# Gated attention, pooling and memory-attention layer followed by a PEER expert layer

A Trainium2 kernel in raw Bass, and a series of changes to it. Each change is traced through the code, then its result is given.

SP streams 347 weight chunks through four `raw` slots. ACT copies each chunk into `w_hi`, Pool subtracts to form `w_lo`, and PE multiplies in three passes that accumulate in eight PSUM banks. ACT and DVE drain the banks for the window, pooling and memory branches, merge them through the gates in `sg` into `part`, `mg_hi` and `mg_lo`, and later build expert activations and gates that SP stores to `a_rows` and `g_rows`. In the last stage SP reloads those rows into four slots of `a_in` and `g_in`, DVE multiplies them, ACT and DVE split the product into `wT_hi` and `wT_lo`, and PE sums it against the remaining chunks. Counting semaphores such as `lo_ready`, `chunk_used`, `weighted` and `merged_lo` order the engines, and DVE also waits on its own instructions.

## The inputs

The reference program's inputs, by name, type and shape:

~~~text
x: float32 [1, 512, 1024]
mem: float32 [1, 256, 1024]
positions: int32 [1, 512]
norm1_g: float32 [1, 1024]
mem_norm_g: float32 [1, 1024]
w_in: float32 [1, 1024, 5376]
w_pool: float32 [1, 4, 128, 128]
pool_scale: float32 [1, 512]
attn_sinks: float32 [1, 16]
w_mem_kv: float32 [1, 1024, 1024]
w_branch_pool: float32 [1, 512, 1024]
w_branch_swa: float32 [1, 1024, 1024]
w_branch_mem: float32 [1, 512, 1024]
w_out: float32 [1, 1024, 1024]
norm2_g: float32 [1, 1024]
peer_w_q: float32 [1, 1024, 2048]
peer_sub_keys: float32 [1, 8, 2, 128, 128]
peer_u: float32 [1, 16384, 1024]
peer_v: float32 [1, 16384, 1024]
final_norm_g: float32 [1024]
~~~

## The kernel

This version passes the check below. Parts that the changes do not touch are left out, as marked.

~~~python
import math
from contextlib import ExitStack
import concourse.bass as bass
import numpy as np
from concourse import mybir
T, D, P = 512, 1024, 128
TT, KC = T // P, D // P
M = 256
MT = M // P
HEAD, WINDOW = 64, 128
POOL_WINDOWS = (2, 4, 8, 16)
PAD = max(POOL_WINDOWS)
PEER_H, TOPK, NKEYS = 8, 16, 128
HK = PEER_H * TOPK
NEXP = NKEYS * NKEYS
NI = NEXP // P
NEG = -1e30
BELOW = -3.0e38
EPS = 1e-6
S_KM, S_VM, S_K, S_V, S_POOL = 0, 4, 8, 10, 11
S_Q, S_QM, S_GATE = 15, 23, 27
GATE_CHUNKS = 5
S_OUT = S_GATE + GATE_CHUNKS * KC
S_PQ = S_OUT + KC
S_U = S_PQ + 2 * PEER_H
S_EV = S_U + NI
CHUNKS = S_EV + NI
RAW = 4
Q_ORDER = [q // 2 + 4 * (q % 2) for q in range(8)]
R_KM, R_K, R_POOL, R_Q, R_QM, R_PQ, R_U = 0, 4, 6, 10, 18, 22, 38
I_PLAIN = 64
TOK_I = T // (NI - I_PLAIN)
STAGE_T = 64
SMALLS = 7
AHEAD = 6
def build(nc, dram, out):
    f32, f32r, bf16, u32, i32 = (mybir.dt.float32, mybir.dt.float32r, mybir.dt.bfloat16,
                                 mybir.dt.uint32, mybir.dt.int32)
    ACT, ALU, AX = mybir.ActivationFunctionType, mybir.AluOpType, mybir.AxisListType
    with ExitStack() as ctx:
        arena_size = 207 * 1024
        arena = ctx.enter_context(nc.sbuf_tensor("arena", [P, arena_size], mybir.dt.uint8))
# ... lines 43 to 45 left out
            def __init__(self, at):
                self.at = at
            def __call__(self, name, shape, dt=f32):
                t = nc.alloc_sbuf_tensor_at(name, [P] + list(shape), dt, offset=arena_at + self.at)
                size = int(np.prod(shape)) * (2 if dt == bf16 else 4)
                self.at += (size + 31) // 32 * 32
                assert self.at <= arena_size, (name, self.at)
                return t
# ... lines 54 to 71 left out
        rstd = keep("rstd", [8])
        mx = keep("mx", [8])
        mcap = keep("mcap", [8])
        negm = keep("negm", [8])
        sdiff = keep("sdiff", [8])
        sexp = keep("sexp", [8])
        rsum = keep("rsum", [8])
# ... lines 79 to 94 left out
        sinT = a("sinT", [T])
        mask = a("mask", [2, 2 * WINDOW])
        kdup = a("kdup", [2, WINDOW + T])
        vdup = a("vdup", [2, TT + 1, P])
        kmT = a("kmT", [4, M])
        vm = a("vm", [MT, T])
        qr = a("qr", [2, T])
        swp = a("swp", [T])
        prob = a("prob", [TT, 2, 2 * WINDOW])
        probT = a("probT", [2, T])
        g = Place(y.at)
# ... lines 106 to 117 left out
        IF = r("IF", [TT, HK])
        JF = r("JF", [TT, HK])
        FV = r("FV", [TT, HK])
        IT = r("IT", [T])
        JT = r("JT", [T])
        GT = r("GT", [T])
# ... lines 124 to 153 left out
        bank = [ctx.enter_context(nc.psum_tensor(f"bank{b}", [P, 512], f32)) for b in range(8)]
        def sem(name):
            return ctx.enter_context(nc.semaphore(name))
        raw_loaded = [sem(f"raw_loaded{i}") for i in range(RAW)]
        hi_ready, lo_ready, chunk_used = sem("hi_ready"), sem("lo_ready"), sem("chunk_used")
        proj_read = sem("proj_read")
# ... lines 160 to 177 left out
        gated, branch_read = sem("gated"), sem("branch_read")
        merged, merged_hi, merged_lo = sem("merged"), sem("merged_hi"), sem("merged_lo")
        x2_ready = sem("x2_ready")
        sub_done, sub_read = sem("sub_done"), sem("sub_read")
# ... lines 182 to 193 left out
            def __init__(self, eng, own):
                self.eng, self.own, self.value, self.made = eng, own, 0, 0
            def __call__(self, ins):
                ins.then_inc(self.own, 1)
                self.value, self.made = self.value + 1, self.made + 1
                self.eng.wait_ge(self.own, self.value)
        @block.sync
        def _(sp):
            stream = dram["stream"]
            a_rows = dram["a"]
            g_rows = dram["g"]
            def load(n, slot, fresh=False):
                if not fresh:
                    sp.wait_ge(lo_ready, n - RAW + 1)
                sp.dma_start(raw[:, slot, :], stream[bass.ds(n, 1), :, :].rearrange("n p c -> p (n c)")
                             ).then_inc(raw_loaded[slot], 16)
            for n in range(RAW):
                load(n, n, fresh=True)
            first_u = S_U + AHEAD
            with sp.Fori(RAW, first_u // RAW * RAW - RAW + 1, RAW) as n0:
                for k in range(RAW):
                    load(n0 + k, k)
            for n in range(first_u // RAW * RAW, first_u):
                load(n, n % RAW)
            def store_a(i, parity):
                sp.wait_ge(proj_read, i + (R_U + 1))
                sp.dma_start(a_rows[bass.ds(i, 1), :, :].rearrange("n p c -> p (n c)"),
                             abuf[:, parity, :]).then_inc(a_stored[parity], 16)
            with sp.Fori(0, I_PLAIN - RAW + 1, RAW) as i0:
                for k in range(RAW):
                    load(i0 + (first_u + k), (first_u + k) % RAW)
                    store_a(i0 + k, k % 2)
            per = STAGE_T // TOK_I
            with sp.Fori(0, T // STAGE_T - 2 + 1, 2) as b0:
                for half in range(2):
                    for k in range(per):
                        at = I_PLAIN + half * per + k
                        load(b0 * per + (first_u + at), (first_u + at) % RAW)
                        store_a(b0 * per + at, at % 2)
                    sp.wait_ge(gate_read, (b0 + (half + 1)) * (2 * per) + 2)
                    sp.dma_start(g_rows[:, :, bass.ds((b0 + half) * STAGE_T, STAGE_T)].rearrange("i j t -> j i t"),
                                 gstage[:, half, :, :]).then_inc(g_stored[half], 16)
            for parity in range(2):
                sp.wait_ge(a_stored[parity], 16 * NI // 2)
                sp.wait_ge(g_stored[parity], 16 * (T // STAGE_T) // 2)
            def reload(i, slot, fresh=False):
                if not fresh:
                    sp.wait_ge(weighted, i - 3)
                sp.dma_start(a_in[:, slot, :], a_rows[bass.ds(i, 1), :, :].rearrange("n p c -> p (n c)")
                             ).then_inc(ag_loaded[slot], 16)
                sp.dma_start(g_in[:, slot, :], g_rows[bass.ds(i, 1), :, :].rearrange("n p c -> p (n c)")
                             ).then_inc(ag_loaded[slot], 16)
            nxt = first_u + NI
            for i in range(4):
                reload(i, i, fresh=True)
                load(nxt + i, (nxt + i) % RAW)
            sp.dma_start(gfin[:, :], dram["gfin"].broadcast_to([P, D])).then_inc(gfin_loaded, 16)
            left = CHUNKS - nxt
            looped = left // 4 * 4
            with sp.Fori(4, looped - 4 + 1, 4) as i0:
                for k in range(4):
                    reload(i0 + k, k)
                    load(i0 + (nxt + k), (nxt + k) % RAW)
            for i in range(looped, NI):
                reload(i, i % 4)
                if i < left:
                    load(nxt + i, (nxt + i) % RAW)
            for t in range(TT):
                sp.wait_ge(final_ready, t + 1)
                sp.dma_start(out[t * P:(t + 1) * P, :], x_sb[:, t, :]).then_inc(out_stored, 16)
            sp.wait_ge(out_stored, 16 * TT)
        @block.gpsimd
        def _(pool):
            step = Steps(pool, pool_step)
            step(pool.memset(ident[:, :], 0.0))
            pool.affine_select(out=ident[:, :], in_=ident[:, :], compare_op=ALU.not_equal, fill=1.0,
                               base=0, pattern=[[-1, P]], channel_multiplier=1).then_inc(consts, 1)
            step(pool.memset(mask[:, :, :], 0.0))
            for f in range(2):
                step(pool.affine_select(out=mask[:, f, :], in_=mask[:, f, :], compare_op=ALU.is_ge, fill=NEG,
                                        base=WINDOW, pattern=[[-1, 2 * WINDOW]], channel_multiplier=1))
                step(pool.affine_select(out=mask[:, f, :], in_=mask[:, f, :], compare_op=ALU.is_ge, fill=NEG,
                                        base=-1, pattern=[[1, 2 * WINDOW]], channel_multiplier=-1))
            step(pool.affine_select(out=mask[:, 0, :], in_=mask[:, 0, :], compare_op=ALU.is_ge, fill=NEG,
                                    base=-WINDOW, pattern=[[1, 2 * WINDOW]], channel_multiplier=0))
            pool.iota(iota_b[:, :], pattern=[[1, NKEYS]], base=0, channel_multiplier=0,
                      allow_small_or_imprecise_dtypes=True)
            pool.iota(iota_k[:, :], pattern=[[1, TOPK]], base=0, channel_multiplier=0,
                      allow_small_or_imprecise_dtypes=True)
            pool.iota(rcnt[:, :, :], pattern=[[0, 4], [1, PAD]], base=1, channel_multiplier=0,
                      allow_small_or_imprecise_dtypes=True).then_inc(consts, 1)
            def low(n, k):
                pool.wait_ge(hi_ready, n + 1)
                pool.tensor_tensor(w_lo[:, k % 2, :], raw[:, k % RAW, :], w_hi[:, k % 2, :].bitcast(f32),
                                   ALU.subtract).then_inc(lo_ready, 1)
            with pool.Fori(0, CHUNKS // RAW * RAW - RAW + 1, RAW) as n0:
                for k in range(RAW):
                    low(n0 + k, k)
            for n in range(CHUNKS // RAW * RAW, CHUNKS):
                low(n, n)
        @block.tensor
        def _(pe):
            passes = ((w_hi, 0), (w_hi, 1), (w_lo, 0))
            def chunk(n):
                pe.wait_ge(lo_ready, n + 1)
            def product(dst, slot, rhs, k0=0, k1=KC, r0=0, used=True):
                for k in range(k0, k1):
                    for wi, (w, low) in enumerate(passes):
                        last = pe.matmul(dst, w[:, slot, k * P:(k + 1) * P], rhs[low][:, r0 + k - k0, :],
                                         start=(k == k0 and wi == 0), stop=(k == k1 - 1 and wi == 2))
                if used:
                    last.then_inc(chunk_used, 1)
                return last
# ... lines 307 to 309 left out
            def project(n, rn, rhs, cols=T, strict=False):
                chunk(n)
                if strict:
                    pe.wait_ge(proj_read, rn)
                elif rn >= 2:
                    pe.wait_ge(proj_read, rn - 1)
                product(bank[rn % 2][:, 0:cols], n % 2, rhs)
# ... lines 317 to 336 left out
            def turn(src, tok_ready, first, base):
                for k in range(KC):
                    if k >= 4 or not first:
                        pe.wait_ge(turned_lo, base + max(k - 3, 0))
                    for t in range(TT):
                        if k == 0:
                            pe.wait_ge(normed, tok_ready + t)
                        last = pe.transpose(bank[4 + k % 4][:, t * P:(t + 1) * P],
                                            src[:, t, k * P:(k + 1) * P], ident[:, :])
                    last.then_inc(turned, 1)
            turn(xn, 2, True, KC)
            pe.wait_ge(turned_lo, 2 * KC)
            for j in range(2):
# ... lines 350 to 358 left out
            def mix(gi):
                pe.wait_ge(pooled, gi + 1)
                if gi >= 2:
                    pe.wait_ge(y_lo, gi - 1)
                if gi < 2:
                    pe.wait_ge(vm_read, 1)
                pe.matmul(bank[2 + gi % 2][:, :], wpool[:, gi, :], ub[:, PAD:], start=True,
                          stop=True).then_inc(mixed, 1)
            for gi in range(4):
                project(S_POOL + gi, R_POOL + gi, hT)
                if gi >= 1:
                    mix(gi - 1)
            project(S_Q, R_Q, hT)
            mix(3)
            for u in range(8):
                kv = u % 2
                pe.wait_ge(rotated, 2 + u + 1)
                if u == 0:
                    pe.wait_ge(y_lo, 4)
                else:
                    pe.wait_ge(y_lo, 4 + u)
                for n in range(TT):
                    for h in range(2):
                        last = pe.matmul(bank[2 + 2 * h + n // 2][:, n % 2 * 2 * WINDOW:(n % 2 + 1) * 2 * WINDOW],
                                         qr[h * HEAD:(h + 1) * HEAD, u % 2, n * P:(n + 1) * P],
                                         kdup[h * HEAD:(h + 1) * HEAD, kv, n * P:n * P + 2 * WINDOW],
                                         start=True, stop=True)
                        if n % 2:
                            last.then_inc(scored, 1)
                project(S_Q + u + 1, R_Q + u + 1, hT)
                if u == 0:
                    pe.wait_ge(v_ready, 1)
                pe.wait_ge(score_read, 4 * (u + 1))
                for n in range(TT + 1):
                    if n < TT:
                        pe.wait_ge(prob_ready, 4 * u + n + 1)
                        if 4 * u + n >= 2:
                            pe.wait_ge(probT_read, 4 * u + n - 1)
                        for h in range(2):
                            for half in range(2):
                                last = pe.transpose(bank[6 + n % 2][:, (2 * h + half) * P:(2 * h + half + 1) * P],
                                                    prob[:, n, h, half * P:(half + 1) * P], ident[:, :])
                        last.then_inc(probT_done, 1)
                    if n >= 1:
                        pe.wait_ge(probT_read, 4 * u + n)
# ... lines 404 to 409 left out
            for u in range(4):
                pe.wait_ge(proj_read, R_QM + u + 1)
                pe.wait_ge(y_lo, 12 + u)
                for n in range(TT):
                    pe.matmul(bank[2 + n][:, 0:M], qr[:, u % 2, n * P:(n + 1) * P], kmT[:, u, :],
                              start=True, stop=True).then_inc(scored, 1)
                if u < 3:
                    project(S_QM + u + 1, R_QM + u + 1, hT)
# ... lines 418 to 434 left out
            pe.wait_ge(y_lo, 16)
            with pe.Fori(0, KC - 2 + 1, 2) as c0:
                for dc in range(2):
                    for b in range(3):
# ... lines 439 to 451 left out
            pe.wait_ge(branch_read, 3 * KC + 3)
            pe.wait_ge(merged_lo, KC)
            def spread_sum(slot, lhs, first, final):
                for t in range(TT):
                    for w, low_l in ((w_hi, 0), (w_lo, 0), (w_hi, 1)):
                        for half in range(2):
                            last = pe.matmul(bank[2 * t + half][:, :], lhs[low_l][:, t * P:(t + 1) * P],
                                             w[:, slot, half * 512:(half + 1) * 512],
                                             start=first and low_l == 0 and w is w_hi, stop=final and low_l == 1)
                last.then_inc(chunk_used, 1)
                return last
# ... lines 463 to 468 left out
            pe.wait_ge(turned_lo, 3 * KC)
            with pe.Fori(0, 2 * PEER_H - 2 + 1, 2) as c0:
                for dc in range(2):
                    n, rn = S_PQ + dc, R_PQ + dc
# ... lines 473 to 475 left out
                for dc in range(2):
                    pe.wait_ge(proj_read, c0 + (R_PQ + dc + 1))
                    pe.wait_ge(sub_read, c0 + (dc + 1))
                    for t in range(TT):
                        last = pe.matmul(bank[2 + dc][:, t * P:(t + 1) * P], qs[:, dc, t * P:(t + 1) * P],
                                         subkeys[:, bass.ds(c0 + dc, 1), :], start=True, stop=True)
                    last.then_inc(sub_done, 1)
            def experts(i0, di):
                n, rn = S_U + di, R_U + di
                chunk(n + i0)
                pe.wait_ge(proj_read, rn - 1 + i0)
                product(bank[rn % 2][:, :], n % 2, hT)
            with pe.Fori(0, I_PLAIN - 2 + 1, 2) as i0:
                for di in range(2):
                    experts(i0, di)
# ... lines 491 to 496 left out
            pe.wait_ge(spread_read, 1)
            with pe.Fori(0, NI - I_PLAIN - 2 + 1, 2) as i0:
                for di in range(2):
                    experts(i0 + I_PLAIN, di)
                    for b in range(2):
# ... lines 502 to 508 left out
                        last.then_inc(gate_mm, 1)
            pe.wait_ge(gate_read, 2 * (NI - I_PLAIN) + 2)
            pe.wait_ge(proj_read, R_U + NI)
            def weigh(i0, di, first=False, final=False):
                n = S_EV + di
                chunk(n + i0)
                pe.wait_ge(weighted_lo, i0 + (di + 1))
                return spread_sum(n % 2, (wT_hi[:, di % 2, :], wT_lo[:, di % 2, :]), first, final)
            for i in range(2):
                weigh(0, i, first=(i == 0))
            with pe.Fori(2, NI - 2 - 2 + 1, 2) as i0:
                for di in range(2):
                    weigh(i0, di)
            for i in range(NI - 2, NI):
                weigh(0, i, final=(i == NI - 1))
        @block.scalar
        def _(act):
# ... lines 526 to 535 left out
            for dst, src in smalls:
                act.dma_start(dst, src).then_inc(small_loaded, 16)
            def split(base, loop=0):
                slot = base % RAW
                act.wait_ge(raw_loaded[slot], loop * (16 // RAW) + (base // RAW + 1) * 16)
                if base >= 2:
                    act.wait_ge(chunk_used, loop + (base - 1))
                act.activation(w_hi[:, base % 2, :], raw[:, slot, :], ACT.Copy).then_inc(hi_ready, 1)
# ... lines 544 to 548 left out
            act.activation(std[:, 0:MT], ssum[:, 0:MT], ACT.Sqrt, scale=1.0 / D,
                           bias=eps[:, :]).then_inc(std_ready, 1)
            split(0)
            split(1)
            act.wait_ge(x_loaded, 16 * TT)
            for t in range(TT):
# ... lines 555 to 566 left out
            for h in range(4):
                act.wait_ge(chunk_used, S_KM + h + 1)
                split(S_KM + h + 2)
                act.activation(kmT[:, h, :], bank[(R_KM + h) % 2][:, 0:M], ACT.Copy).then_inc(proj_read, 1)
            for q in range(4):
                split(S_VM + q + 2)
            for m in range(MT):
                last = act.activation(vm[:, m, :], bank[2 + m][:, :], ACT.Copy)
            last.then_inc(vm_read, 1)
            def turn_high(gain, base):
                for k in range(KC):
                    act.wait_ge(turned, base + k + 1)
                    act.activation(hT_hi[:, k, :], bank[4 + k % 4][:, :], ACT.Copy,
                                   scale=gains[:, gain, k:k + 1]).then_inc(turned_hi, 1)
            turn_high(0, KC)
            def swap(j, rn, n):
                act.wait_ge(chunk_used, n + 1)
                if j >= 1:
                    act.wait_ge(rotated, j)
                for qd in range(4):
                    last = act.activation(swp[32 * qd:32 * qd + 32, :],
                                          bank[rn % 2][32 * (qd ^ 1):32 * (qd ^ 1) + 32, :], ACT.Copy)
                last.then_inc(swapped, 1)
            for j in range(2):
                split(S_K + j + 2)
                swap(j, R_K + j, S_K + j)
            split(S_V + 2)
            act.wait_ge(chunk_used, S_V + 1)
            act.wait_ge(eps_set, 2)
# ... lines 596 to 601 left out
            def mix_high(gi):
                act.wait_ge(mixed, gi + 1)
                act.activation(yT_hi[:, gi, :], bank[2 + gi % 2][:, :], ACT.Copy,
                               scale=pscale[:, gi:gi + 1]).then_inc(y_hi, 1)
            for gi in range(4):
                split(S_POOL + gi + 2)
                if gi >= 1:
                    mix_high(gi - 1)
            split(S_Q + 2)
            swap(2, R_Q, S_Q)
            mix_high(3)
            for u in range(8):
                act.wait_ge(capped, u + 1)
                for n in range(TT):
                    for h in range(2):
                        last = act.activation(prob[:, n, h, :], prob[:, n, h, :], ACT.Exp, scale=HEAD ** -0.5,
                                              bias=negm[:, 2 * n + h:2 * n + h + 1],
                                              accum_out=rsum[:, 2 * n + h:2 * n + h + 1])
                act.activation(sexp[:, :], sdiff[:, :], ACT.Exp).then_inc(expd, 1)
                split(S_Q + u + 3)
                if u < 7:
                    swap(3 + u, R_Q + u + 1, S_Q + u + 1)
# ... lines 624 to 634 left out
            for u in range(4):
# ... lines 636 to 640 left out
                if u < 3:
                    split(S_QM + u + 3)
                    act.wait_ge(chunk_used, S_QM + u + 2)
                    act.activation(qr[:, (u + 1) % 2, :], bank[(R_QM + u + 1) % 2][:, :],
# ... lines 645 to 650 left out
            act.sem_inc(gated, 3)
            with act.Fori(0, KC - 4 + 1, 4) as c0:
                for dc in range(4):
                    for q in range(GATE_CHUNKS):
                        base = S_GATE + GATE_CHUNKS * dc + q
                        split(base + 2, loop=c0 * GATE_CHUNKS)
                        if q == 0:
                            act.wait_ge(branch_read, c0 * 3 + (3 * dc + 3))
# ... lines 659 to 663 left out
            for k in range(KC):
                split(S_OUT + k + 2)
            for t in range(TT):
                act.wait_ge(x2_ready, t + 1)
# ... lines 668 to 671 left out
            turn_high(2, 2 * KC)
            with act.Fori(0, 2 * PEER_H - 4 + 1, 4) as c0:
                for dc in range(4):
                    base = S_PQ + dc
                    act.wait_ge(chunk_used, base + 1 + c0)
                    split(base + 2, loop=c0)
                    act.activation(qs[:, dc % 2, :], bank[(R_PQ + dc) % 2][:, :], ACT.Copy).then_inc(proj_read, 1)
            def gelu(i0, di):
                base = S_U + di
                split(base + 2, loop=i0)
                act.wait_ge(chunk_used, base + 1 + i0)
                if not (isinstance(i0, int) and i0 + di < 2):
                    act.wait_ge(a_stored[di % 2], (i0 + (di - di % 2)) * 8)
                act.activation(abuf[:, di % 2, :], bank[(R_U + di) % 2][:, :],
                               ACT.Gelu_apprx_tanh).then_inc(proj_read, 1)
            for i in range(4):
                gelu(0, i)
            with act.Fori(4, I_PLAIN - 4 + 1, 4) as i0:
                for di in range(4):
                    gelu(i0, di)
            act.wait_ge(shifted, 1)
            act.activation(FV[:, :, :], FV[:, :, :], ACT.Exp).then_inc(exp_final, 1)
            per = STAGE_T // TOK_I
            act.sem_inc(gate_read, 2)
            def gates_out(i0, first=False):
                for half in range(2):
                    if not first:
                        act.wait_ge(g_stored[half], i0 * (8 // per))
                    for k in range(per):
                        di = half * per + k
                        gelu(i0 + I_PLAIN, di)
                        for b in range(2):
                            act.wait_ge(gate_mm, i0 * 2 + (2 * di + b + 1))
                            t0 = k * TOK_I + b * TOK_I // 2
                            act.activation(gstage[:, half, :, t0:t0 + TOK_I // 2].rearrange("p i t -> p t i"),
                                           bank[2 + b][:, :].rearrange("p (t i) -> p t i", i=NKEYS),
                                           ACT.Copy).then_inc(gate_read, 1)
            gates_out(0, first=True)
            with act.Fori(2 * per, NI - I_PLAIN - 2 * per + 1, 2 * per) as i0:
                gates_out(i0)
            def weigh_high(i0, di, more=True):
                act.wait_ge(weighted, i0 + (di + 1))
                act.activation(wT_hi[:, di % 2, :], wf[:, di % 2, :], ACT.Copy).then_inc(weighted_hi, 1)
                if more:
                    split(S_EV + di + 2, loop=i0)
            for i in range(4):
                weigh_high(0, i)
            with act.Fori(4, NI - 4 - 4 + 1, 4) as i0:
                for di in range(4):
                    weigh_high(i0, di)
            for i in range(NI - 4, NI):
                weigh_high(0, i, more=(i < NI - 2))
            for t in range(TT):
                act.wait_ge(x3_ready, t + 1)
                step(act.activation(junk[:, :], x_sb[:, t, :], ACT.Square, accum_out=ssum[:, t:t + 1]))
                act.activation(std[:, t:t + 1], ssum[:, t:t + 1], ACT.Sqrt, scale=1.0 / D,
                               bias=eps[:, :]).then_inc(final_std, 1)
        @block.vector
        def _(dve):
            step = Steps(dve, dve_step)
            dve.memset(eps[:, :], EPS).then_inc(eps_set, 1)
            dve.memset(kdup[:, :, 0:WINDOW], 0.0)
            for buf in (ub, sA, sB):
                dve.memset(buf[:, 0:PAD], 0.0)
            dve.memset(vdup[:, :, 0, :], 0.0).then_inc(eps_set, 1)
            def normalise(dst, src, nt, col, ready):
                dve.wait_ge(std_ready, ready)
                step(dve.reciprocal(rstd[:, col:col + nt], std[:, col:col + nt]))
                for t in range(nt):
                    last = dve.tensor_scalar(dst[:, t, :], src[:, t, :], rstd[:, col + t:col + t + 1], None, ALU.mult)
                    if nt == TT or t == nt - 1:
                        last.then_inc(normed, 1)
            normalise(memn, mem_sb, MT, 0, 1)
# ... lines 745 to 775 left out
            def turn_low(gain, base):
                for k in range(KC):
                    dve.wait_ge(turned_hi, base + k + 1)
                    dve.scalar_tensor_tensor(out=hT_lo[:, k, :], in0=bank[4 + k % 4][:, :],
                                             scalar=gains[:, gain, k:k + 1], in1=hT_hi[:, k, :].bitcast(f32),
                                             op0=ALU.mult, op1=ALU.subtract).then_inc(turned_lo, 1)
            turn_low(0, KC)
            dve.wait_ge(sines, 2)
            def rotate(j, rn, dst):
                dve.wait_ge(swapped, j + 1)
                dve.tensor_tensor(dst, bank[rn % 2][:, :], cosT[:, :], ALU.mult).then_inc(proj_read, 1)
                step(dve.tensor_tensor(swp[:, :], swp[:, :], sinT[:, :], ALU.mult))
                dve.tensor_tensor(dst, dst, swp[:, :], ALU.add).then_inc(rotated, 1)
            for j in range(2):
                rotate(j, R_K + j, kdup[:, j, WINDOW:])
            def window(gi):
                dve.wait_ge(chunk_used, S_POOL + gi + 1)
# ... lines 793 to 810 left out
            def mix_low(gi):
                dve.wait_ge(y_hi, gi + 1)
                dve.scalar_tensor_tensor(out=yT_lo[:, gi, :], in0=bank[2 + gi % 2][:, :],
                                         scalar=pscale[:, gi:gi + 1], in1=yT_hi[:, gi, :].bitcast(f32),
                                         op0=ALU.mult, op1=ALU.subtract).then_inc(y_lo, 1)
            for gi in range(4):
                window(gi)
                if gi >= 1:
                    mix_low(gi - 1)
            rotate(2, R_Q, qr[:, 0, :])
            mix_low(3)
            for u in range(8):
                pair = [b[:, :].rearrange("p (n h) -> p n h", h=2) for b in (mx, mcap, sdiff)]
                if u >= 1:
                    dve.wait_ge(probT_done, 4 * u)
                for b in range(4):
                    j, h = b // 2, b % 2
                    dve.wait_ge(scored, 4 * u + b + 1)
                    seen = mask[:, :, :] if j == 0 else mask[:, 1:2, :].broadcast_to([P, 2, 2 * WINDOW])
                    dve.tensor_tensor(prob[:, 2 * j:2 * j + 2, h, :],
                                      bank[2 + 2 * h + j][:, :].rearrange("p (n k) -> p n k", n=2), seen,
                                      ALU.add).then_inc(score_read, 1)
                    dve.wait_ge(score_read, 4 * u + b + 1)
                    last = dve.reduce_max(pair[0][:, 2 * j:2 * j + 2, h:h + 1], prob[:, 2 * j:2 * j + 2, h, :], AX.X)
                step(last)
                if u >= 1:
                    dve.wait_ge(expd, u)
                snk = sinks[:, 2 * u:2 * u + 2].unsqueeze(1).broadcast_to([P, TT, 2])
                step(dve.scalar_tensor_tensor(out=pair[1], in0=pair[0], scalar=HEAD ** -0.5, in1=snk,
                                              op0=ALU.mult, op1=ALU.max))
                dve.tensor_scalar(negm[:, :], mcap[:, :], -1.0, None, ALU.mult)
                dve.tensor_tensor(pair[2], snk, pair[1], ALU.subtract).then_inc(capped, 1)
                dve.wait_ge(expd, u + 1)
                step(dve.tensor_tensor(den[:, :], rsum[:, :], sexp[:, :], ALU.add))
                step(dve.reciprocal(rinv[:, :], den[:, :]))
                for n in range(TT):
                    for h in range(2):
                        last = dve.tensor_scalar(prob[:, n, h, :], prob[:, n, h, :],
                                                 rinv[:, 2 * n + h:2 * n + h + 1], None, ALU.mult)
                    last.then_inc(prob_ready, 1)
                if u < 7:
                    rotate(3 + u, R_Q + u + 1, qr[:, (u + 1) % 2, :])
                dve.wait_ge(y_hi, 4 + u + 1)
                for h in range(2):
                    rows = slice(h * HEAD, (h + 1) * HEAD)
                    last = dve.tensor_tensor(yT_lo[rows, 8 + u, :], bank[2 + h][rows, :],
                                             yT_hi[rows, 8 + u, :].bitcast(f32), ALU.subtract)
                last.then_inc(y_lo, 1)
            for u in range(4):
                for n in range(TT):
                    dve.wait_ge(scored, 32 + 4 * u + n + 1)
                    last = dve.reduce_max(mx[:, n:n + 1], bank[2 + n][:, 0:M], AX.X)
                step(last)
                dve.wait_ge(probT_done, 32 + 2 * u)
                dve.tensor_scalar(negm[:, 0:TT], mx[:, 0:TT], -(P ** -0.5), None, ALU.mult).then_inc(capped, 1)
                dve.wait_ge(score_read, 32 + 4 * (u + 1))
                step(dve.reciprocal(rinv[:, 0:TT], rsum[:, 0:TT]))
                for n in range(TT):
                    dve.tensor_scalar(prob[:, n, 0, :], prob[:, n, 0, :], rinv[:, n:n + 1], None,
                                      ALU.mult).then_inc(prob_ready, 1)
                dve.wait_ge(y_hi, 12 + u + 1)
                dve.tensor_tensor(yT_lo[:, 4 + u, :], bank[2][:, :], yT_hi[:, 4 + u, :].bitcast(f32),
                                  ALU.subtract).then_inc(y_lo, 1)
            dve.sem_inc(branch_read, 3)
            first_step, per_turn = step.value, 1
            with dve.Fori(0, KC) as c:
                step.value, step.made = c * per_turn + first_step, 0
                dve.wait_ge(gated, c * 3 + 6)
                dve.wait_ge(chunk_used, c * GATE_CHUNKS + (S_GATE + GATE_CHUNKS))
                for q, b in enumerate((3, 5, 4)):
                    dve.tensor_tensor(part[:, q, :], sg[:, q, :], bank[b][:, :], ALU.mult).then_inc(branch_read, 1)
                dve.wait_ge(branch_read, c * 3 + 6)
                step(dve.tensor_tensor(part[:, 1, :], part[:, 1, :], part[:, 2, :], ALU.add))
                dve.tensor_tensor(part[:, 0, :], part[:, 0, :], part[:, 1, :], ALU.add).then_inc(merged, 1)
                dve.wait_ge(merged_hi, c + 1)
                dve.tensor_tensor(mg_lo[:, bass.ds(c, 1), :], part[:, 0:1, :],
                                  mg_hi[:, bass.ds(c, 1), :].bitcast(f32), ALU.subtract).then_inc(merged_lo, 1)
                dve.wait_ge(merged_lo, c + 1)
                assert step.made == per_turn
            step.value = first_step + per_turn * KC
            dve.wait_ge(chunk_used, S_PQ)
            for t in range(TT):
                for half in range(2):
                    cols = slice(half * 512, (half + 1) * 512)
                    last = dve.tensor_tensor(x_sb[:, t, cols], x_sb[:, t, cols], bank[2 * t + half][:, :], ALU.add)
                last.then_inc(x2_ready, 1)
            normalise(x2n, x_sb, TT, 0, 3)
            turn_low(2, 2 * KC)
            dve.sem_inc(sub_read, 2)
            with dve.Fori(0, 2 * PEER_H - 2 + 1, 2) as c0:
                for dc in range(2):
                    dve.wait_ge(sub_done, c0 + (dc + 1))
                    dve.tensor_copy(sc[:, :, bass.ds(c0 + dc, 1), :],
                                    bank[2 + dc][:, :].rearrange("p (t a n) -> p t a n", t=TT, a=1)
                                    ).then_inc(sub_read, 1)
            dve.wait_ge(sub_read, 2 * PEER_H + 2)
            halves = [(h, q) for h in range(PEER_H) for q in range(2)]
            hrow = lambda buf, h: buf[:, h, :]
            s1 = lambda buf, h, q: buf[:, h, q * NKEYS:(q + 1) * NKEYS]
            all2 = "p h (a b) -> p h a b"
            def best(src, spare, vals, inds):
# ... lines 912 to 923 left out
                dve.drain()
            with dve.Fori(0, TT) as t:
                scur4 = scur[:, :, :].rearrange("p h (q n) -> p (h q) n", q=2)
                dve.tensor_copy(scur4.unsqueeze(1), sc[:, bass.ds(t, 1), :, :])
# ... lines 928 to 977 left out
            def one_hots(i0, di, first=False):
                for b in range(2):
                    if not first:
                        dve.wait_ge(gate_mm, i0 * 2 + (2 * di + b - 3))
                    for tk in range(TOK_I // 2):
                        at = b * (TOK_I // 2) + tk
                        col = bass.ds(i0 * TOK_I + (di * TOK_I + at), 1)
                        dve.tensor_scalar(ohJ[:, di, at, :], iota_b[:, :], JT[:, col], None, ALU.is_equal)
                        for q, gate in enumerate((GT, R1, R2)):
                            last = dve.tensor_scalar(ohI[:, di, at, q, :], iota_b[:, :], IT[:, col], gate[:, col],
                                                     ALU.is_equal, ALU.mult)
                    last.then_inc(hot_ready, 1)
            for di in range(2):
                one_hots(0, di, first=True)
            with dve.Fori(2, NI - I_PLAIN - 2 + 1, 2) as i0:
                for di in range(2):
                    one_hots(i0, di)
            def weigh(i0, di, first=False):
                dve.wait_ge(ag_loaded[di], i0 * 8 + 32)
                if not first:
                    dve.wait_ge(chunk_used, i0 + (S_EV + di - 1))
                dve.tensor_tensor(wf[:, di % 2, :], a_in[:, di, :], g_in[:, di, :], ALU.mult).then_inc(weighted, 1)
                dve.wait_ge(weighted_hi, i0 + (di + 1))
                dve.tensor_tensor(wT_lo[:, di % 2, :], wf[:, di % 2, :], wT_hi[:, di % 2, :].bitcast(f32),
                                  ALU.subtract).then_inc(weighted_lo, 1)
            for i in range(4):
                weigh(0, i, first=(i < 2))
            with dve.Fori(4, NI - 4 + 1, 4) as i0:
                for di in range(4):
                    weigh(i0, di)
# ... lines 1008 to 1019 left out
def layout(inputs):
# ... lines 1021 to 1028 left out
    def cols(w, idx):
        w = w[:, idx]
        return w.reshape(-1, P, P).transpose(1, 0, 2).reshape(P, -1)
# ... lines 1032 to 1049 left out
    chunks += [cols(f("peer_w_q")[0], slice(c * P, (c + 1) * P)) for c in range(2 * PEER_H)]
    u = f("peer_u")[0].reshape(NI, P, KC, P).transpose(0, 3, 2, 1).reshape(NI, P, D)
    stream = np.concatenate([np.stack(chunks), u, f("peer_v")[0].reshape(NI, P, D)], axis=0)
    assert stream.shape == (CHUNKS, P, D)
    half = HEAD // 2
# ... lines 1055 to 1068 left out
def kernel(**inputs):
# ... lines 1070 to 1073 left out
    for name, a in layout(inputs).items():
        arrays[name] = np.ascontiguousarray(a)
        dram[name] = nc.dram_tensor(name, arrays[name].shape, mybir.dt.from_np(arrays[name].dtype),
                                    kind="ExternalInput").ap()
    for name in ("a", "g"):
        dram[name] = nc.dram_tensor(name + "_rows", (NI, P, T), mybir.dt.float32, kind="Internal").ap()
    out = nc.dram_tensor("out", (T, D), mybir.dt.float32, kind="ExternalOutput").ap()
# ... lines 1081 to 1084 left out
~~~

## The check

Each version is built for the chip and then run in the instruction-level simulator with its race detector on. The run must end, and the outputs must be finite and agree with the reference within bounds. A version can fail by a data race (a PSUM bank conflict among them), a semaphore race, a deadlock, NaN or inf, wrong values, a read of memory that it has not written, or a refusal by the build. The simulator fills memory that was never written with NaN and refuses most reads of bytes that still belong to an earlier tile.

## Change 1, to the kernel above

~~~diff
--- before.py
+++ after.py
@@ -243,21 +243,21 @@
                              ).then_inc(ag_loaded[slot], 16)
                 sp.dma_start(g_in[:, slot, :], g_rows[bass.ds(i, 1), :, :].rearrange("n p c -> p (n c)")
                              ).then_inc(ag_loaded[slot], 16)
-            nxt = first_u + NI
             for i in range(4):
                 reload(i, i, fresh=True)
-                load(nxt + i, (nxt + i) % RAW)
             sp.dma_start(gfin[:, :], dram["gfin"].broadcast_to([P, D])).then_inc(gfin_loaded, 16)
+            nxt = first_u + NI
             left = CHUNKS - nxt
             looped = left // 4 * 4
-            with sp.Fori(4, looped - 4 + 1, 4) as i0:
+            with sp.Fori(0, looped - 4 + 1, 4) as i0:
                 for k in range(4):
-                    reload(i0 + k, k)
                     load(i0 + (nxt + k), (nxt + k) % RAW)
+                    reload(i0 + (k + 4), k)
             for i in range(looped, NI):
-                reload(i, i % 4)
                 if i < left:
                     load(nxt + i, (nxt + i) % RAW)
+                if i + 4 < NI:
+                    reload(i + 4, i % 4)
             for t in range(TT):
                 sp.wait_ge(final_ready, t + 1)
                 sp.dma_start(out[t * P:(t + 1) * P, :], x_sb[:, t, :]).then_inc(out_stored, 16)
@@ -709,18 +709,18 @@
             gates_out(0, first=True)
             with act.Fori(2 * per, NI - I_PLAIN - 2 * per + 1, 2 * per) as i0:
                 gates_out(i0)
-            def weigh_high(i0, di, more=True):
+            def weigh_high(i0, di):
                 act.wait_ge(weighted, i0 + (di + 1))
                 act.activation(wT_hi[:, di % 2, :], wf[:, di % 2, :], ACT.Copy).then_inc(weighted_hi, 1)
-                if more:
+            weigh_high(0, 0)
+            with act.Fori(0, NI - 4 - 4 + 1, 4) as i0:
+                for di in range(4):
+                    weigh_high(i0, di + 1)
                     split(S_EV + di + 2, loop=i0)
-            for i in range(4):
-                weigh_high(0, i)
-            with act.Fori(4, NI - 4 - 4 + 1, 4) as i0:
-                for di in range(4):
-                    weigh_high(i0, di)
-            for i in range(NI - 4, NI):
-                weigh_high(0, i, more=(i < NI - 2))
+            for i in range(NI - 4, NI - 1):
+                weigh_high(0, i + 1)
+                if i < NI - 2:
+                    split(S_EV + i + 2)
             for t in range(TT):
                 act.wait_ge(x3_ready, t + 1)
                 step(act.activation(junk[:, :], x_sb[:, t, :], ACT.Square, accum_out=ssum[:, t:t + 1]))
@@ -836,6 +836,7 @@
                 if u >= 1:
                     dve.wait_ge(expd, u)
                 snk = sinks[:, 2 * u:2 * u + 2].unsqueeze(1).broadcast_to([P, TT, 2])
+                pair = [b[:, :].rearrange("p (n h) -> p n h", h=2) for b in (mx, mcap, sdiff)]
                 step(dve.scalar_tensor_tensor(out=pair[1], in0=pair[0], scalar=HEAD ** -0.5, in1=snk,
                                               op0=ALU.mult, op1=ALU.max))
                 dve.tensor_scalar(negm[:, :], mcap[:, :], -1.0, None, ALU.mult)
~~~

The SP tail now issues the first four `reload` calls together and pairs each later `load` with the `reload` four ahead, `weigh_high` runs one step before `split`, and `pair` is rebuilt. Two things are to be checked: whether `weigh_high` for the next index overwrites `wT_hi` only after its previous matmuls finish, without circular waiting, and whether each `reload` refills a consumed `a_in`/`g_in` slot exactly once.

For index i + 1, `weigh_high(i0, di + 1)` writes half (i + 1) % 2 of `wT_hi`, last read for index i - 1. Its wait on `weighted` needs the DVE product of index i + 1, and DVE holds that product until `chunk_used` reaches 219 + i. PE supplies that count with the last matmul on chunk 218 + i, index i - 1, which itself waited on `weighted_lo`. Indices 0 and 1 have no earlier weighting matmuls.

That chain uses `weigh_high` up to index i and `split` up to 218 + i, both earlier on ACT, so it never needs the `split(221 + i)` now behind it. The trips cover indices 0, 1–124 and 125–127, and splits 221–344, 345 and 346.

`reload(i, slot)` waits for `weighted` at i - 3, the product of index i - 4 that read slot i % 4. Indices 0–3 come first, behind SP's waits for every `a_stored` and `g_stored` store, which end the expert and gate work; the loop issues 4–123 and the tail 124–127. The load of chunk 225 + i depends, through `split(221 + i)`, on products up to i + 1, while reloads up to i + 3 are already issued. The rebuilt `pair` names the same views.

Verdict: it passes the check.

Result: the version passed the check.

## Change 2, to the kernel above

~~~diff
--- before.py
+++ after.py
@@ -836,6 +836,7 @@
                 if u >= 1:
                     dve.wait_ge(expd, u)
                 snk = sinks[:, 2 * u:2 * u + 2].unsqueeze(1).broadcast_to([P, TT, 2])
+                pair = [b[:, :].rearrange("p (n h) -> p n h", h=2) for b in (mx, mcap, sdiff)]
                 step(dve.scalar_tensor_tensor(out=pair[1], in0=pair[0], scalar=HEAD ** -0.5, in1=snk,
                                               op0=ALU.mult, op1=ALU.max))
                 dve.tensor_scalar(negm[:, :], mcap[:, :], -1.0, None, ALU.mult)
@@ -885,7 +886,6 @@
                 dve.wait_ge(merged_hi, c + 1)
                 dve.tensor_tensor(mg_lo[:, bass.ds(c, 1), :], part[:, 0:1, :],
                                   mg_hi[:, bass.ds(c, 1), :].bitcast(f32), ALU.subtract).then_inc(merged_lo, 1)
-                dve.wait_ge(merged_lo, c + 1)
                 assert step.made == per_turn
             step.value = first_step + per_turn * KC
             dve.wait_ge(chunk_used, S_PQ)
~~~

The change rebuilds the same `pair` views before the sink computation and drops the vector engine's wait on `merged_lo` at the end of each merge turn. Two things are to be checked: whether the next turn's write of `part[:, 0, :]` is ordered after the `mg_lo` subtraction that reads it, and whether every `mg_lo` slice is complete before `spread_sum` reads it.

In turn c the subtraction into `mg_lo` reads `part[:, 0:1, :]` and increments `merged_lo`. DVE's last wait before it, `dve.wait_ge(merged_hi, c + 1)`, covers only earlier work. Turn c + 1 opens with waits for `gated` at 3c + 9 and `chunk_used` at 5c + 37, then its `q = 0` product writes `part[:, 0, :]`. Those counts come from ACT and PE. ACT enters that turn on `branch_read` at 3c + 6, which turn c's three products already supply, ahead of the subtraction.

So from turn 0 to turn 1 the write of `part[:, 0, :]` is unordered against the subtraction's read. The Trainium skill's VectorE page calls the gap between two DVE instructions no data-visibility fence; its measured damage is to reads after writes, whereas here it is the check's ordering rule for a write after a read that is broken.

Each of the 8 turns fills its own slice, `bass.ds(c, 1)`, and adds one to `merged_lo`. PE executes `pe.wait_ge(merged_lo, KC)` before `spread_sum`, so the slices are complete there. The race on `part` remains.

Verdict: it fails with a data race.

Result: the version failed with a data race.

~~~text
RaceCondition: Single-core race (core 0)
WRITE(part_97) without proper synchronization with prior op READ(part_97) which is DVE instruction #351, but this WRITE is only synchronized with DVE instructions through #350.
Prior Instruction I-5207 : DVE TensorTensor out=[dt.float32r@mg_lo_95_set:R[DVE_tmp_5214][[4096, 128], [1, 512]]] in=[dt.float32@part_97_set:[[1536, 128], [1, 512]], dt.float32@mg_hi_94_set:R[DVE_tmp_5212][[4096, 128], [1, 512]]] op=AluOpType.subtract  update:S[merged_lo]++1
Current Instruction I-5195 : DVE TensorTensor wait:S[chunk_used]>=R[DVE_tmp_5192] out=[dt.float32@part_97_set:[[1536, 128], [1, 512]]] in=[dt.float32@sg_96_set:[[1536, 128], [1, 512]], dt.float32@bank3_set:[[512, 128], [1, 512]]] op=AluOpType.mult  update:S[branch_read]++1
~~~

## Change 3, to the kernel above

~~~diff
--- before.py
+++ after.py
@@ -243,21 +243,21 @@
                              ).then_inc(ag_loaded[slot], 16)
                 sp.dma_start(g_in[:, slot, :], g_rows[bass.ds(i, 1), :, :].rearrange("n p c -> p (n c)")
                              ).then_inc(ag_loaded[slot], 16)
-            nxt = first_u + NI
             for i in range(4):
                 reload(i, i, fresh=True)
-                load(nxt + i, (nxt + i) % RAW)
             sp.dma_start(gfin[:, :], dram["gfin"].broadcast_to([P, D])).then_inc(gfin_loaded, 16)
+            nxt = first_u + NI
             left = CHUNKS - nxt
             looped = left // 4 * 4
-            with sp.Fori(4, looped - 4 + 1, 4) as i0:
+            with sp.Fori(0, looped - 4 + 1, 4) as i0:
                 for k in range(4):
-                    reload(i0 + k, k)
                     load(i0 + (nxt + k), (nxt + k) % RAW)
+                    reload(i0 + (k + 4), k)
             for i in range(looped, NI):
-                reload(i, i % 4)
                 if i < left:
                     load(nxt + i, (nxt + i) % RAW)
+                if i + 4 < NI:
+                    reload(i + 4, i % 4)
             for t in range(TT):
                 sp.wait_ge(final_ready, t + 1)
                 sp.dma_start(out[t * P:(t + 1) * P, :], x_sb[:, t, :]).then_inc(out_stored, 16)
@@ -379,7 +379,7 @@
                     pe.wait_ge(y_lo, 4 + u)
                 for n in range(TT):
                     for h in range(2):
-                        last = pe.matmul(bank[2 + 2 * h + n // 2][:, n % 2 * 2 * WINDOW:(n % 2 + 1) * 2 * WINDOW],
+                        last = pe.matmul(bank[2 + n][:, h * 256:(h + 1) * 256],
                                          qr[h * HEAD:(h + 1) * HEAD, u % 2, n * P:(n + 1) * P],
                                          kdup[h * HEAD:(h + 1) * HEAD, kv, n * P:n * P + 2 * WINDOW],
                                          start=True, stop=True)
~~~

The change reorders the SP tail so `reload` runs four indices ahead and follows `load`, and places window scores by block `n` across banks, with heads side by side. Two things are to be checked: whether each `reload` refills a consumed `a_in`/`g_in` slot exactly once, and whether the scores and `scored` increments match the `bank[2 + 2 * h + j]` reads into `prob`.

`reload(i, slot)` waits for `weighted` at i - 3, the DVE product of index i - 4, the last reader of slot i % 4. Indices 0–3 are issued first, the loop issues 4–123 and the tail 124–127, so each slot is refilled once per index after its product.

For `n = 0` the two trips of `h` issue consecutive matmuls into `bank[2 + n]`, columns 0:256 and 256:512, on all 128 partitions. Their `qr` and `kdup` operands start at partition 0 for h = 0 and 64 for h = 1, which makes them different row tiles. `pe.wait_ge(y_lo, 4)` stands before the first; the second follows without a wait. The Trainium skill's PSUM page says such writes to one bank and quadrant collide and must be ordered by software. These two collide in bank 2.

The readers do not match either: `bank[2 + 2 * h + j]` expects two blocks of one head, but bank 2 holds both heads of block 0, and bank 4 is read at the second `scored` increment, which belongs to block 1. The collision is met first, because it precedes every `scored` increment.

Verdict: it fails with a data race.

Result: the version failed with a data race.

~~~text
PsumBankConflict: PSUM bank conflict (core 0): PE WRITE(bank2) and the earlier PE WRITE(bank2) both use PSUM bank 2, partitions 0-31, and nothing orders them: the earlier instruction is PE instruction #461 and engine PE is only synchronized with PE instructions through #460. PSUM collision: two Tensor Engine matmuls from different row tiles (stationary operands at SBUF partitions 0 and 64, tiling mode 64x128) write the same PSUM bank quadrant (partitions 0-127 and 0-127) without ordering. The PE array runs different row tiles of one tiling mode concurrently; on trn2 this is NRT error 1004 (PSUM_COLLISION) at 4 or more fp32 columns per matmul and silently wrong sums at 1-2 columns. Order the two with a semaphore wait, or put them on different banks. (neuron-cc's scheduler fences such pairs, in a pass concourse does not run; Tile serializes the accesses to each PSUM bank.)
[cut]
~~~

## Change 4, to the kernel above

~~~diff
--- before.py
+++ after.py
@@ -243,21 +243,21 @@
                              ).then_inc(ag_loaded[slot], 16)
                 sp.dma_start(g_in[:, slot, :], g_rows[bass.ds(i, 1), :, :].rearrange("n p c -> p (n c)")
                              ).then_inc(ag_loaded[slot], 16)
-            nxt = first_u + NI
             for i in range(4):
                 reload(i, i, fresh=True)
-                load(nxt + i, (nxt + i) % RAW)
             sp.dma_start(gfin[:, :], dram["gfin"].broadcast_to([P, D])).then_inc(gfin_loaded, 16)
+            nxt = first_u + NI
             left = CHUNKS - nxt
             looped = left // 4 * 4
-            with sp.Fori(4, looped - 4 + 1, 4) as i0:
+            with sp.Fori(0, looped - 4 + 1, 4) as i0:
                 for k in range(4):
-                    reload(i0 + k, k)
                     load(i0 + (nxt + k), (nxt + k) % RAW)
+                    reload(i0 + (k + 4), k)
             for i in range(looped, NI):
-                reload(i, i % 4)
                 if i < left:
                     load(nxt + i, (nxt + i) % RAW)
+                if i + 4 < NI:
+                    reload(i + 4, i % 4)
             for t in range(TT):
                 sp.wait_ge(final_ready, t + 1)
                 sp.dma_start(out[t * P:(t + 1) * P, :], x_sb[:, t, :]).then_inc(out_stored, 16)
~~~

The change issues the first four `reload` calls and the `gfin` load before any `peer_v` tail `load`, then issues each `load` ahead of the `reload` four indices later. Two things are to be checked: whether the earlier transfers into `a_in`, `g_in` and `gfin` touch only bytes no longer in use, and whether the new order covers every index once without circular waits through `lo_ready` and `weighted`.

Before any `reload`, SP waits for each `a_stored` at 1024 and each `g_stored` at 64. The last `store_a` needed `proj_read` at 166, and the last `gstage` store needed `gate_read` at 130, two preset plus 128 copies. The Trainium skill's DMA page places such waits on the issuing sequencer, before dispatch. Expert products and gate matmuls have therefore ended when slots 0–3 of `a_in` and `g_in` are filled. `gfin` already arrives during the weighting of later indices, beside `raw`, `wf`, `wT_hi` and `wT_lo`; issuing it sooner adds only the turns of the first indices, which use the same buffers as the later ones.

The loop's `i0` runs 0–116, giving loads 225–344 and reloads 4–123; the tail adds loads 345 and 346 and reloads 124–127.

The load of chunk 225 + i waits for `lo_ready` at 222 + i. Through `split(221 + i)` that needs PE to finish index i, whose reload was issued four steps earlier. `reload(i + 4, k)` waits for product i, which needs PE at index i - 2 and chunk 217 + i, and, through the `weigh_high` of index i - 1 behind `split(219 + i)`, chunk 219 + i, all issued earlier. Both waits point backwards in SP's order.

Verdict: it passes the check.

Result: the version passed the check.
